# A change to a kernel

A Trainium2 kernel in raw Bass. Each change is traced through the code before it is run; then its result is given, and at the end why.

## The inputs

From the reference program:

~~~python
D_MODEL = 1024
BATCH = 1
SEQ = 256
DEPTH = 2
GRID_W = 64
CTX_LEN = 256
N_MIXERS = 2
N_ATTN_LAYERS = (DEPTH + 1) // 2
N_POOL_LAYERS = DEPTH // 2
N_MOD = 6
N_HEADS = 8
HEAD_DIM = 64
V_DIM = 2 * HEAD_DIM
ROPE_THETA = 10000.0
Q_BLOCK = 128
POOL_WINDOWS = (2, 4, 8, 16)
N_POOL_GROUPS = 4
POOL_GROUP_DIM = D_MODEL // N_POOL_GROUPS
N_EXPERTS = 32
N_EXPERT_GROUPS = 4
EXPERTS_PER_GROUP = N_EXPERTS // N_EXPERT_GROUPS
TOP_K = 2
D_EXPERT = D_MODEL // 2
MOE_BLOCK = 256
NORM_EPS = 1e-6
kernel_name = 'hybrid_diffattn_pool_moe_dit'
_drawn_inputs = setup_inputs
def setup_inputs(seed: int = 0) -> dict:
    key = jax.random.key(seed)
    ks = jax.random.split(key, 26)
    f32 = jnp.float32
    D = D_MODEL
    G = POOL_GROUP_DIM
    def nrm(k, shape, scale):
        return jax.random.normal(k, shape, f32) * scale
    return {
        'x': nrm(ks[0], (BATCH, SEQ, D), 1.0),
        'c': nrm(ks[1], (BATCH, D), 1.0),
        'ctx': nrm(ks[2], (BATCH, CTX_LEN, D), 1.0),
        'c_ctx': nrm(ks[3], (D,), 1.0),
        'ada_w': nrm(ks[4], (DEPTH, D, N_MOD * D), 0.5 * D ** -0.5),
        'ada_b': nrm(ks[5], (DEPTH, N_MOD * D), 0.01),
        'norm1_g': 1.0 + nrm(ks[6], (DEPTH, D), 0.05),
        'norm2_g': 1.0 + nrm(ks[7], (DEPTH, D), 0.05),
        'attn_w_in': nrm(ks[8], (N_ATTN_LAYERS, D, 3 * D), D ** -0.5),
        'attn_w_out': nrm(ks[9], (N_ATTN_LAYERS, N_HEADS * V_DIM, D), (N_HEADS * V_DIM) ** -0.5),
        'attn_q_gain': 1.0 + nrm(ks[10], (N_ATTN_LAYERS, HEAD_DIM), 0.05),
        'attn_k_gain': 1.0 + nrm(ks[11], (N_ATTN_LAYERS, HEAD_DIM), 0.05),
        'attn_lq1': nrm(ks[12], (N_ATTN_LAYERS, HEAD_DIM), 0.1),
        'attn_lk1': nrm(ks[13], (N_ATTN_LAYERS, HEAD_DIM), 0.1),
        'attn_lq2': nrm(ks[14], (N_ATTN_LAYERS, HEAD_DIM), 0.1),
        'attn_lk2': nrm(ks[15], (N_ATTN_LAYERS, HEAD_DIM), 0.1),
        'attn_sub_gain': 1.0 + nrm(ks[16], (N_ATTN_LAYERS, V_DIM), 0.05),
        'pool_w_in': nrm(ks[17], (N_POOL_LAYERS, D, D), D ** -0.5),
        'pool_w_group': nrm(ks[18], (N_POOL_LAYERS, N_POOL_GROUPS, G, G), G ** -0.5),
        'pool_scale': 1.0 + nrm(ks[19], (N_POOL_LAYERS, D), 0.1),
        'pool_w_out': nrm(ks[20], (N_POOL_LAYERS, D, D), D ** -0.5),
        'router_w': nrm(ks[21], (D, N_EXPERTS), D ** -0.5),
        'router_b': nrm(ks[22], (N_EXPERTS,), 0.01),
        'moe_w_gate': nrm(ks[23], (DEPTH, N_EXPERTS, D, D_EXPERT), D ** -0.5),
        'moe_w_up': nrm(ks[24], (DEPTH, N_EXPERTS, D, D_EXPERT), D ** -0.5),
        'moe_w_down': nrm(ks[25], (DEPTH, N_EXPERTS, D_EXPERT, D), D_EXPERT ** -0.5),
    }
def setup_inputs(seed=0):
    import zlib
    import numpy as np
    out = dict(_drawn_inputs(seed))
    spreads = {}
    factors = {'attn_q_gain': 5.665, 'attn_lq2': 8.0, 'router_b': 3.139}
    for name, (base, spread) in spreads.items():
        noise = np.random.default_rng([zlib.crc32(name.encode()), seed]).standard_normal(out[name].shape)
        drawn = base * np.exp(spread * noise) if base else spread * noise
        out[name] = jnp.asarray(drawn.astype(out[name].dtype))
    for name, factor in factors.items():
        out[name] = (out[name] * factor).astype(out[name].dtype)
    return out
~~~

## The kernel

This version passes the check below. Parts that the changes do not touch are left out, as marked.

~~~python
import math
from contextlib import ExitStack
import numpy as np
import concourse.bass as bass
from concourse import mybir
F32 = mybir.dt.float32
BF16 = mybir.dt.bfloat16
I32 = mybir.dt.int32
ALU = mybir.AluOpType
ACT = mybir.ActivationFunctionType
AX = mybir.AxisListType.X
P = 128
D = 1024
KC = D // P
SEQ = 256
NT = SEQ // P
HEADS, HD = 8, 64
EPS = 1e-6
LAM_INIT = 0.8 - 0.6 * math.exp(-0.3 * 0)
SCALE = HD ** -0.5
NE, NG, PER_G = 32, 4, 8
# ... lines 22 to 43 stand in the diff
N_VEC = V_ADA + 64
R_QG, R_KG, R_LQ, R_RB = 0, 64, 128, 384
N_ROW = 416
# ... lines 47 to 53 left out
def constants():
    c = np.zeros((P, N_CONST_D), np.float32)
    r = np.arange(P)
    c[:, C_ID:C_ID + P] = np.eye(P)
# ... lines 58 to 70 stand in the diff
    t = np.arange(SEQ)
    ar = (t // 64).astype(np.float32)[:, None] * inv
    ac = (t % 64).astype(np.float32)[:, None] * inv
# ... lines 74 to 79 left out
def program(nc, x_d, ctx_d, ada_w, ada_b, w_in, w_out, pool_in, pool_grp, pool_out, router_w,
            w_gate, w_up, w_down, vec_d, row_d, const_d, rope_d, inv_n_d, out_d):
    stack = ExitStack()
    with stack:
        def sb(name, n, dt=F32):
            return stack.enter_context(nc.sbuf_tensor(name, [P, n], dt))
        def sem(name):
# ... lines 87 to 95 stand in the diff
        rope_g = sb("rope_g", 4 * 2 * HD)
        ccols = sb("ccols", KC * 32)
# ... lines 98 to 100 left out
        ov_info = sb("ov_info", 8, I32)
        PS = stack.enter_context(nc.psum_tensor("PS", [P, 8, 512], F32))
        def bank(i, n=1):
            return PS[:, i, :] if n == 1 else PS[:, i:i + n, :].rearrange("p b n -> p (b n)")
        ident = const[:, C_ID:C_ID + P]
# ... lines 106 to 112 left out
        work = 28672
# ... lines 114 to 120 left out
        xn0 = ring[:, work + 5120:work + 7168].rearrange("p (t d) -> p t d", t=NT)
        rope_raw = ring[:, work + 7168:work + 7424].rearrange("p (a t d) -> p a t d", a=2, t=NT)
# ... lines 123 to 128 stand in the diff
        wmix = ring[:, work + 3072:work + 4096].rearrange("p (b n) -> p b n", b=2)
        wT = ring[:, work + 4096:work + 5120].rearrange("p (b c n) -> p b c n", b=2, c=4)
# ... lines 131 to 139 stand in the diff
        slot = [ring[:, 12288 * i:12288 * (i + 1)] for i in range(3)]
# ... lines 141 to 162 stand in the diff
        def t2(ap):
            return ap.rearrange("p (t e) -> p t e", t=NT)
# ... lines 165 to 174 left out
        ssn, msn = stat[:, 12:14], stat[:, 14:16]
# ... lines 176 to 183 left out
        def col(l, what):
            c = 32 * l + 8 * what
            return cols[:, c:c + 8]
# ... lines 187 to 191 left out
        rw_in, bias0_in, bias1_in = sem("rw_in"), sem("bias0_in"), sem("bias1_in")
        unit_in = [[sem(f"unit_in_{u}_{half}") for half in range(2)] for u in range(3)]
        w_in_s = {n: sem(f"w{n}_in") for n in "vqo"}
        chain = sem("chain")
        zeroed, minus_half, silu_c, lam_sum, lam_exp = (sem(n) for n in ("zeroed", "minus_half", "silu_c", "lam_sum", "lam_exp"))
        ss_ready, ms_ready, pow_done, xn0_ready = (sem(n) for n in ("ss_ready", "ms_ready", "pow_done", "xn0_ready"))
        mod_mm, mod_raw, mod_fin, mod_used, ada_acc = (sem(n) for n in ("mod_mm", "mod_raw", "mod_fin", "mod_used", "ada_acc"))
        xt_x, xt_c, h_x, h_c = (sem(n) for n in ("xt_x", "xt_c", "h_x", "h_c"))
        proj_done, proj_used, sq_ready, qn_ready, kq_tr, kq_in = (sem(n) for n in ("proj_done", "proj_used", "sq_ready", "qn_ready", "kq_tr", "kq_in"))
        scored, max_ready, exp_done, w_ready, w_tr, wT_ready, pv_done, o_ready, on_ready, o_tr, oT_ready = (
            sem(n) for n in ("scored", "max_ready", "exp_done", "w_ready", "w_tr", "wT_ready", "pv_done", "o_ready", "on_ready", "o_tr", "oT_ready"))
        op_done, x_upd, ssn_ready, xn_ready, nt_tr, h2_v, h2_a = (sem(n) for n in ("op_done", "x_upd", "ssn_ready", "xn_ready", "nt_tr", "h2_v", "h2_a"))
        rt_part, rt_sb, rt_logit, lg_ready, lg_exp, rt_sel, rt_cnt, routed = (sem(n) for n in ("rt_part", "rt_sb", "rt_logit", "lg_ready", "lg_exp", "rt_sel", "rt_cnt", "routed"))
        pin_in, pout_in, invn_in, u_done, up_ready, d_ready, y1_done, y1_ready, po_done = (
            sem(n) for n in ("pin_in", "pout_in", "invn_in", "u_done", "up_ready", "d_ready", "y1_done", "y1_ready", "po_done"))
        diag_in, spread_in, spread_mm = sem("diag_in"), sem("spread_in"), sem("spread_mm")
        out_stored, borders = sem("out_stored"), sem("borders")
        class Layer:
            def __init__(self, l):
                self.l = l
                self.gu_in = [sem(f"gu_in{l}_{i}") for i in range(3)]
# ... lines 213 to 223 stand in the diff
        ov_slot = [L.slot(NE - 1) for L in layers]
        block = stack.enter_context(nc.Block())
        @block.sync
        def _(sp):
            def rows_of(w, c0, n):
                return w.rearrange("(k p) n -> p k n", p=P)[:, :, c0:c0 + n]
            def load_expert(L, e, s, freed=False):
                for part in range(2):
                    if freed:
                        sp.wait_ge((L.gu_half, L.gu_done)[part], e - 2)
                    for a, w in enumerate((w_gate, w_up)):
                        sp.dma_start(gu_w[s][:, a, 4 * part:4 * part + 4, :],
                                     w[L.l, e].rearrange("(p k) f -> p k f", p=P)[:, 4 * part:4 * part + 4, :]
                                     ).then_inc((L.gu_in, L.gu2_in)[part][s], 16)
# ... lines 238 to 289 left out
            for L in layers:
# ... lines 291 to 306 left out
                n_ov = sp.value_load(ov_info[0:1, OVER:OVER + 1], min_val=0, max_val=OVER)
# ... lines 308 to 316 left out
                if L.l == 0:
# ... lines 318 to 320 left out
                    sp.dma_start(TMP[:, 0:1024], inv_n_d[0].partition_broadcast(P)).then_inc(invn_in, 16)
# ... lines 322 to 326 left out
        def _(pool):
            nc.gpsimd.memset(mhalf[:, :], -0.5).then_inc(minus_half, 1)
            pool.wait_ge(minus_half, 1)
            def inverse_root(n, ap):
                pool.wait_ge(ms_ready, n + 1)
                nc.gpsimd.tensor_tensor(ap, ap, mhalf[:, 0:ap.shape[1]], ALU.pow).then_inc(pow_done, 1)
            inverse_root(0, ms0[:, 0:2])
            inverse_root(1, ms0[:, 2:4])
            for n in range(6):
# ... lines 336 to 343 stand in the diff
            def ada_mm(i, u):
                if i == 0:
# ... lines 346 to 348 left out
                for half in range(2):
                    pe.wait_ge(unit_in[u][half], 16 * UNIT_LOADS[u].index(i) + 16)
# ... lines 351 to 501 left out
            def norm_transpose(n):
                pe.wait_ge(xn_ready, 2 * n + 2)
                for k in range(KC):
                    if k >= 4:
                        pe.wait_ge((h2_v, h2_a)[k % 2], 4 * n + (k - 4) // 2 + 1)
                    for t in range(NT):
                        ins = tr(PS[:, 4 + k % 4, P * t:P * t + P], xn[:, t, P * k:P * k + P], ident)
                    ins.then_inc(nt_tr, 1)
# ... lines 510 to 516 stand in the diff
                                 start=c == 0, stop=c == 1)
                ins.then_inc(rt_part, 1)
# ... lines 519 to 524 left out
                chosen = t2(rt(8))
# ... lines 526 to 529 left out
                mm(PS[:, 2, 64:96], ones, chosen[:, 1, :], start=False, stop=True).then_inc(rt_cnt, 1)
            def accumulate_zero(start, done=None):
                z = ccols[:, :].bitcast(BF16)
                for b in range(4):
# ... lines 534 to 555 stand in the diff
            def down(s):
                for c in range(4):
# ... lines 558 to 563 left out
            def combine():
                for t in range(NT):
                    for f in range(2):
# ... lines 567 to 615 stand in the diff
                step(BODY * TURNS, 0, TURNS)
                step(BODY * TURNS + 1, 1, TURNS, last=True)
                n_ov = pe.value_load(ov_info[0:1, OVER:OVER + 1], min_val=0, max_val=OVER)
                s = ov_slot[L.l]
# ... lines 620 to 639 stand in the diff
            route_products(layers[0])
            experts(layers[0])
# ... lines 642 to 672 left out
        def _(act):
            A = nc.scalar.activation
# ... lines 675 to 712 left out
            def kq_copy(m):
                act.wait_ge(kq_tr, m + 1)
                src = bank(2, 2).rearrange("p (h t) -> p h t", h=HEADS)
# ... lines 716 to 720 left out
            def exponentials(u):
# ... lines 722 to 725 left out
                for m in range(2):
                    ins = A(probs[:, b, m, :], bank(4 + 2 * b + m), ACT.Exp, bias=ust(b, 2 + m),
                            scale=SCALE, accum_out=ust(b, 4 + m))
                ins.then_inc(exp_done, 1)
            def outputs(g):
                act.wait_ge(o_tr, g + 1)
                A(oT[:, 4 * (g % 2):4 * (g % 2) + 4, P * (g // 2):P * (g // 2) + P],
                  bank((2, 2, 0, 1)[g]).rearrange("p (j n) -> p j n", j=4), ACT.Identity,
                  scale=vec[:, V_SUB:V_SUB + 1]).then_inc(oT_ready, 1)
            for n in range(10):
# ... lines 736 to 738 left out
                src = bank(4 + 2 * (n % 2), 2)
# ... lines 740 to 761 left out
            for u in range(16):
# ... lines 763 to 771 left out
                    output_copy(u - 1)
                if u in (6, 10, 14):
# ... lines 774 to 781 stand in the diff
                for t in range(NT):
                    act.wait_ge(x_upd, 4 * n + 2 * t + 2)
                    if n or t:
                        act.wait_ge(ssn_ready, 2 * n + t)
                    A(bank(0, 2), x_sb[:, t, :], ACT.Square, accum_out=ssn[:, t:t + 1]).then_inc(ssn_ready, 1)
                for k in range(1, KC, 2):
                    act.wait_ge(nt_tr, 8 * n + k + 1)
                    A(h2T[:, k, :], PS[:, 4 + k % 4, 0:256], ACT.Identity, bias=col(l, what + 1)[:, k:k + 1],
                      scale=col(l, what)[:, k:k + 1]).then_inc(h2_a, 1)
            def route_part(L):
                act.wait_ge(rt_part, L.l + 1)
# ... lines 793 to 852 stand in the diff
                if b < 2:
                    act.wait_ge(borders, 1)
                else:
                    act.wait_ge(d_ready, b // 2)
                nc.scalar.copy(up[:, b % 2, PAD:PAD + SEQ], PS[:, 4 + b % 4, 0:256]).then_inc(up_ready, 1)
            for q in range(8):
                act.wait_ge(y1_done, q + 1)
                A(y1T[:, q, :], PS[:, 4 + q % 4, 0:256], ACT.Identity, scale=vec[:, V_PS + q:V_PS + q + 1]).then_inc(y1_ready, 1)
# ... lines 861 to 863 left out
            for q in range(4):
                t, half = q // 2, slice(512 * (q % 2), 512 * (q % 2) + 512)
                act.wait_ge(x_upd, 12 + q + 1)
                act.dma_start(out_d[0, P * t:P * t + P, half], x_sb[:, t, half]).then_inc(out_stored, 16)
            act.wait_ge(out_stored, 64)
        @block.vector
        def _(dve):
            V = nc.vector
            linked = [0]
            def link(ins):
                linked[0] += 1
                ins.then_inc(chain, 1)
                dve.wait_ge(chain, linked[0])
# ... lines 877 to 891 left out
            for a, r in ((0, R_QG), (2, R_KG)):
# ... lines 893 to 895 left out
                for t in range(NT):
                    to = tab[:, a + 1, t].rearrange("p (q h n) -> p q h n", q=2, h=2)
# ... lines 898 to 905 left out
            def mod_use(i):
# ... lines 907 to 915 left out
                parts = bank(0, 2).rearrange("p (k j m) -> p k j m", k=KC, j=4)
# ... lines 917 to 1064 left out
            def residual(g, first, wait):
                for q in range(4):
# ... lines 1067 to 1069 left out
                    half = slice(512 * (q % 2), 512 * (q % 2) + 512)
                    link(V.tensor_tensor(res_t, bank(first + q), gate_row[g][:, half], ALU.mult))
                    xs = x_sb[:, q // 2, half]
                    V.tensor_tensor(xs, xs, res_t, ALU.add).then_inc(x_upd, 1)
            def norm_part(n, l, what):
                for t in range(NT):
                    dve.wait_ge(ssn_ready, 2 * n + t + 1)
                    dve.wait_ge(x_upd, 4 * n + 2 * t + 2)
                    V.tensor_scalar(msn[:, t:t + 1], ssn[:, t:t + 1], 1.0 / D, EPS, ALU.mult, ALU.add).then_inc(ms_ready, 1)
# ... lines 1079 to 1085 left out
                for k in range(0, KC, 2):
                    dve.wait_ge(nt_tr, 8 * n + k + 1)
                    V.tensor_scalar(h2T[:, k, :], PS[:, 4 + k % 4, 0:256], col(l, what)[:, k:k + 1],
                                    col(l, what + 1)[:, k:k + 1], ALU.mult, ALU.add).then_inc(h2_v, 1)
            def across(ap, n=NE):
                return ap.unsqueeze(2).broadcast_to([P, NT, n])
            def row(c, n, m=NT):
# ... lines 1093 to 1105 stand in the diff
                link(V.reduce_max(mx, pr, AX))
                V.tensor_tensor(pr, pr, across(mx), ALU.subtract).then_inc(lg_ready, 1)
# ... lines 1108 to 1142 left out
                V.tensor_tensor(chosen, oh1, oh2, ALU.add).then_inc(rt_sel, 1)
                link(V.tensor_tensor(v12, v1, v2, ALU.add))
                link(V.reciprocal(v12, v12))
                V.tensor_tensor(gate[:, 0:2], v1, v12, ALU.mult)
# ... lines 1147 to 1155 stand in the diff
                link(V.tensor_tensor_scan(cum, const[:, C_ONES:C_ONES + 32], ov, 0.0, ALU.mult, ALU.add))
                link(V.tensor_tensor(before, cum, ov, ALU.subtract))
# ... lines 1158 to 1161 left out
                    ins = V.tensor_tensor(oh, pd, oh, ALU.mult)
                link(ins)
# ... lines 1164 to 1207 stand in the diff
                        hidden(e + 2)
                with dve.Fori(0, TURNS) as it:
                    for c in range(BODY):
                        step(BODY * it + c, c, it)
# ... lines 1212 to 1226 stand in the diff
                            lower_outputs(0).then_inc(L.ov_dve, 1)
            residual(0, 4, lambda q: dve.wait_ge(op_done, q + 1))
# ... lines 1229 to 1232 left out
            residual(1, 0, lambda q: dve.wait_ge(layers[0].acc_done, q + 1))
# ... lines 1234 to 1255 left out
def kernel(**inputs):
# ... lines 1257 to 1264 left out
    row = np.concatenate([a[n].reshape(-1) for n in ("attn_q_gain", "attn_k_gain", "attn_lq1", "attn_lk1", "attn_lq2",
                                                     "attn_lk2", "router_b")])[None]
    const, rope, inv_n = constants()
# ... lines 1268 to 1275 left out
~~~

## The check

Each version is built for the chip and then run in the instruction-level simulator with its race detector on. The run must end, and the outputs must be finite and agree with the reference within bounds. A version can fail by a data race, a semaphore race, a deadlock, NaN or inf, wrong values, a read of memory that it has not written, or a refusal by the build. The simulator fills memory that was never written with NaN and refuses most reads of bytes that still belong to an earlier tile.

## Change 1, to the kernel above

~~~diff
--- before.py
+++ after.py
@@ -22,22 +22,20 @@
 FF = 512
 SLOTS = 64
 OVER = (2 * SEQ) // (SLOTS + 1)
-GRP = 3
-BODY = 2 * GRP
+PAIR = 2 * SLOTS
+BODY = 6
 TURNS = NE // BODY
-GW = GRP * SLOTS
+HALF = SEQ
 WINDOWS = (2, 4, 8, 16)
 PAD = max(WINDOWS) // 2
 UP = SEQ + 2 * PAD
 C_ID, C_TRI, C_ONES, C_SEL = 0, 128, 256, 384
 C_IOTA = 512
-C_STACK = C_IOTA + GW
+C_STACK = C_IOTA + HALF
 C_W4 = C_STACK + 32
 C_W32 = C_W4 + 4
-C_BASE = C_W32 + 32
-C_DELTA = C_BASE + 32
-C_TILE = C_DELTA + 32
-N_CONST = C_TILE + 8
+C_DELTA = C_W32 + 32
+N_CONST = C_DELTA + 32
 C_DIAG = N_CONST
 N_CONST_D = C_DIAG + 16
 V_C, V_N1, V_N2, V_PS, V_SUB, V_ADA = 0, 16, 32, 48, 56, 57
@@ -58,13 +56,11 @@
     c[:, C_TRI:C_TRI + P] = r[:, None] < r[None, :]
     c[:, C_ONES:C_ONES + P] = 1
     c[::32, C_SEL:C_SEL + P] = 1
-    c[:, C_IOTA:C_IOTA + GW] = np.arange(GW)
+    c[:, C_IOTA:C_IOTA + HALF] = np.arange(HALF)
     c[:, C_STACK:C_STACK + 32] = r[:, None] % 32 == np.arange(32)
     c[:, C_W4:C_W4 + 4] = NG - np.arange(4)
     c[:, C_W32:C_W32 + 32] = NE - np.arange(32)
-    c[:, C_BASE:C_BASE + 32] = SLOTS * np.arange(32)
     c[:, C_DELTA:C_DELTA + 32] = NE * SLOTS - SLOTS - SLOTS * np.arange(32)
-    c[:, C_TILE:C_TILE + 8] = np.arange(8)
     c[:, C_DIAG:C_DIAG + 16] = r[:, None] % 16 == np.arange(16)
     half = HD // 2
     inv = (10000.0 ** (-np.arange(0, half, 2, dtype=np.float32) / half)).astype(np.float32)
@@ -87,9 +83,10 @@
             return stack.enter_context(nc.semaphore(name))
         ring = sb("ring", 36864)
         X = sb("X", 2048)
-        HT = sb("HT", 4096)
-        KT = sb("KT", 4096)
-        QT = sb("QT", 2048)
+        KQH = sb("KQH", 10240)
+        KT = KQH[:, 0:4096]
+        QT = KQH[:, 4096:6144]
+        HT = KQH[:, 6144:10240]
         TMP = sb("TMP", 2048)
         const = sb("const", N_CONST)
         vec = sb("vec", N_VEC)
@@ -123,6 +120,7 @@
         rows = ring[:, work + 7424:work + 7424 + N_ROW]
         lam_t = ring[:, work + 7840:work + 7968]
         diag = ring[:, work + 7968:work + 7984]
+        nt_tmp = ring[:, work + 7984:work + 8016]
         spread_t = rb[:, 0:768].rearrange("p (i b k) -> p i b k", i=6, b=16)
         spread_l = ra[:, 0:768]
         probs = ring[:, work + 1024:work + 3072].rearrange("p (b m n) -> p b m n", b=2, m=2)
@@ -131,9 +129,9 @@
         o_sb = ring[:, work + 5120:work + 6144].rearrange("p (b n) -> p b n", b=8)
         ctx_sb = TMP[:, :].rearrange("p (t d) -> p t d", t=NT)
         hT = HT[:, :].rearrange("p (k t) -> p k t", k=KC)
-        oT = HT[:, 0:2048].rearrange("p (h t) -> p h t", h=HEADS)
-        h2T = HT[:, 0:2048].rearrange("p (k t) -> p k t", k=KC)
-        gate_row = [TMP[:, 0:1024], TMP[:, 1024:2048], HT[:, 2048:3072], HT[:, 3072:4096]]
+        oT = HT[:, 2048:4096].rearrange("p (h t) -> p h t", h=HEADS)
+        h2T = HT[:, 2048:4096].rearrange("p (k t) -> p k t", k=KC)
+        gate_row = [TMP[:, 0:1024], TMP[:, 1024:2048], HT[:, 0:1024], HT[:, 1024:2048]]
         kT = KT[:, :].rearrange("p (h t) -> p h t", h=HEADS)
         qT = QT[:, :].rearrange("p (h t) -> p h t", h=HEADS)
         xn = KT[:, 0:2048].rearrange("p (t d) -> p t d", t=NT)
@@ -141,22 +139,24 @@
         gu_w = [s[:, 0:8192].rearrange("p (a k f) -> p a k f", k=KC, a=2) for s in slot]
         dn_w = [s[:, 8192:12288].rearrange("p (c n) -> p c n", c=4) for s in slot]
         dn_rows = [s[:, 8192:12288].rearrange("p (a b n) -> p a b n", a=2, b=2) for s in slot]
-        xsT = [KT[:, 2048:2048 + KC * GW].rearrange("p (k n) -> p k n", k=KC),
-               QT[:, 0:KC * GW].rearrange("p (k n) -> p k n", k=KC)]
-        silu_sb = KT[:, 3584:3840]
-        h_sb = KT[:, 3840:4096]
-        h_pairs = h_sb.rearrange("p (b q) -> p q b", b=2)
-        res_t = KT[:, 3584:4096]
+        xd0 = 2048
+        dense = KQH[:, xd0:xd0 + 4096].rearrange("p (k n) -> p k n", k=KC)
+        xw = [KT[:, 512 * b:512 * b + 512].rearrange("p (k n) -> p k n", k=KC) for b in range(2)]
+        res_t = QT[:, 0:512]
         rw = QT[:, 1536:1792].rearrange("p (k e) -> p k e", k=KC)
         part_lg = QT[:, 1792:2048]
-        sg = HT[:, 0:768].rearrange("p (t n) -> p t n", t=NT)
-        s01 = HT[:, 768:1152].rearrange("p (t n) -> p t n", t=NT)
-        t_sb = HT[:, 1152:1664]
-        part = [rope_g[:, 0:384].rearrange("p (t n) -> p t n", t=NT), HT[:, 1664:2048].rearrange("p (t n) -> p t n", t=NT)]
+        sg = HT[:, 2048:2304].rearrange("p (t n) -> p t n", t=NT)
+        t_sb = HT[:, 2560:3072]
+        silu_sb = HT[:, 3072:3328]
+        h_sb = HT[:, 3328:3584]
+        h_pairs = h_sb.rearrange("p (b q) -> p q b", b=2)
+        picked = HT[:, 3584:4096].rearrange("p (t n) -> p t n", t=NT)
+        part = [rope_g[:, 256 * a:256 * a + 256].rearrange("p (t n) -> p t n", t=NT) for a in range(2)]
+        part_d = rope_g[:, :].rearrange("p (t n) -> p t n", t=NT)
         y_sb = TMP[:, 0:1024]
-        route = sb("route", 16)
-        pos, gate, pcur = (route[:, 4 * i:4 * i + 4] for i in range(3))
-        nt_tmp = sb("nt_tmp", 32)
+        route = sb("route", 20)
+        pos, gate, pcur, dpos, dpos2 = (route[:, 4 * i:4 * i + 4] for i in range(5))
+        first_slot = HT[:, 2304:2304 + NE + 8].bitcast(I32)
         mhalf = sb("mhalf", 16)
         def rt(i, n=64):
             return TMP[:, 64 * i:64 * i + n]
@@ -213,11 +213,11 @@
                 self.gu2_in = [sem(f"gu2_in{l}_{i}") for i in range(3)]
                 self.gu_half = sem(f"gu_half{l}")
                 self.dn_in = [sem(f"dn_in{l}_{i}") for i in range(3)]
-                (self.shifted, self.parts, self.sg_done, self.s_ready, self.xg_done, self.xs_done, self.gu_done,
+                (self.slots_known, self.picked, self.chosen, self.sg_ready, self.xg_done, self.xs_v, self.xs_a, self.xw_ready, self.gu_done,
                  self.silu_done, self.h_ready, self.tr_done, self.t_ready, self.dn_done, self.y_v, self.y_a, self.acc_done) = (
-                    sem(f"{n}{l}") for n in ("shifted", "parts", "sg_done", "s_ready", "xg_done", "xs_done", "gu_done",
+                    sem(f"{n}{l}") for n in ("slots_known", "picked", "chosen", "sg_ready", "xg_done", "xs_v", "xs_a", "xw_ready", "gu_done",
                                              "silu_done", "h_ready", "tr_done", "t_ready", "dn_done", "y_v", "y_a", "acc_done"))
-                self.ov_in, self.ov_pe, self.ov_act, self.ov_dve = (sem(f"ov_{n}{l}") for n in ("in", "pe", "act", "dve"))
+                self.ov_in, self.ov_pe, self.ov_act, self.ov_dve, self.ov_xw = (sem(f"ov_{n}{l}") for n in ("in", "pe", "act", "dve", "xw"))
             def slot(self, e):
                 return (e + self.l) % 3
         layers = [Layer(0), Layer(1)]
@@ -336,8 +336,36 @@
                 inverse_root(2 + n, msk)
             for g in range(4):
                 inverse_root(8 + g, oms[:, 4 * g:4 * g + 4])
-            for n in range(6):
+            def windows(L):
+                def window(e, b):
+                    slot0 = pool.value_load(first_slot[0:1, e:e + 1] if isinstance(e, int) else first_slot[0:1, bass.ds(e, 1)],
+                                            min_val=0, max_val=2 * SEQ)
+                    return nc.gpsimd.tensor_copy(xw[b], KQH[:, bass.ds(slot0 + xd0, 4096)].rearrange("p (k n) -> p k n", k=KC)[:, :, 0:SLOTS])
+                pool.wait_ge(L.slots_known, 1)
+                pool.wait_ge(L.xs_v, 8)
+                pool.wait_ge(L.xs_a, 8)
+                for e in (1, 2):
+                    window(e, e % 2).then_inc(L.xw_ready, 1)
+                with pool.Fori(0, (NE - 3) // 2) as it:
+                    for c in range(2):
+                        pool.wait_ge(L.gu_done, 2 * it + (2 + c))
+                        window(2 * it + (3 + c), (3 + c) % 2).then_inc(L.xw_ready, 1)
+                pool.wait_ge(L.gu_done, NE - 2)
+                window(NE - 1, (NE - 1) % 2).then_inc(L.xw_ready, 1)
+                pool.wait_ge(routed, L.l + 1)
+                n_ov = pool.value_load(ov_info[0:1, OVER:OVER + 1], min_val=0, max_val=OVER)
+                with pool.If(n_ov > 0):
+                    pool.wait_ge(L.gu_done, NE)
+                    with pool.Fori(0, OVER) as i:
+                        with pool.If(i < n_ov):
+                            pool.wait_ge(L.dn_done, NE + i)
+                            window(i + NE, 0).then_inc(L.ov_xw, 1)
+            inverse_root(12, msn[:, 0:1])
+            inverse_root(13, msn[:, 1:2])
+            windows(layers[0])
+            for n in range(2, 6):
                 inverse_root(12 + n, msn[:, n % 2:n % 2 + 1])
+            windows(layers[1])
         @block.tensor
         def _(pe):
             mm, tr = nc.tensor.matmul, nc.tensor.transpose
@@ -510,7 +538,7 @@
                 pe.wait_ge(h2_v, 4 * n + 4)
                 pe.wait_ge(h2_a, 4 * n + 4)
             def route_products(L):
-                pe.wait_ge(rw_in, 16)
+                pe.wait_ge(rw_in, 16 * (L.l + 1))
                 for c in range(2):
                     for j in range(4):
                         ins = mm(PS[32 * j:32 * j + 32, 0, 0:256], rw[:, 2 * j + c, :], h2T[:, 2 * j + c, :],
@@ -534,22 +562,22 @@
                     ins = mm(bank(b), z[:, 0:128], z[:, :], start=start, stop=not start, skip_group_check=True)
                     if done:
                         ins.then_inc(done, 1)
-            def gather(k0, n, dst):
-                for c in range(2):
-                    for t in range(NT):
-                        ins = mm(PS[:, dst, GW * c:GW * c + n], xn[:, t, P * (k0 + c):P * (k0 + c) + P], s01[:, t, 0:n],
-                                 start=t == 0, stop=t == NT - 1)
+            def gather(half, k):
+                b = 4 + k % 4 if half == 0 else (7, 3)[k % 2]
+                for t in range(NT):
+                    ins = mm(PS[:, b, 0:HALF], xn[:, t, P * k:P * k + P], picked[:, t, :],
+                             start=t == 0, stop=t == NT - 1)
                 return ins
-            def gate_up(s, xs, j, ks):
+            def gate_up(s, xs, ks):
                 for k in ks:
                     for f in range(2):
-                        ins = mm(PS[64 * f:64 * f + 64, 4, :], xs[:, k, SLOTS * j:SLOTS * j + SLOTS],
+                        ins = mm(PS[64 * f:64 * f + 64, 4, :], xs[:, k, 0:SLOTS],
                                  gu_w[s][:, :, k, 256 * f:256 * f + 256], start=k == 0, stop=k == KC - 1)
                 return ins
-            def transposes(first):
-                if first is not None:
+            def transposes(s2):
+                if s2 is not None:
                     for t in range(NT):
-                        tr(PS[:, 5, P * t:P * t + P], sg[:, t, first:first + P], ident)
+                        tr(PS[:, 5, P * t:P * t + P], s2[:, t, :], ident)
                 for c in range(2):
                     ins = tr(PS[:, 5, 256 + P * c:256 + P * c + P], h_sb[:, P * c:P * c + P], ident)
                 return ins
@@ -567,49 +595,48 @@
                         mm(bank(2 * t + f), t_sb[:, P * t:P * t + P], y_sb[:, 512 * f:512 * f + 512], start=False, stop=False,
                            skip_group_check=True)
             def experts(L):
-                pe.wait_ge(L.s_ready, 1)
-                for r in range(4):
-                    if r >= 2:
-                        pe.wait_ge(L.xs_done, r - 1)
-                    gather(2 * r, GW, 7 - r % 2).then_inc(L.xg_done, 1)
-                pe.wait_ge(routed, L.l + 1)
+                pe.wait_ge(L.picked, 1)
+                for k in range(KC):
+                    if k >= 4:
+                        pe.wait_ge((L.xs_v, L.xs_a)[k % 2], (k - 4) // 2 + 1)
+                    gather(0, k).then_inc(L.xg_done, 1)
+                pe.wait_ge(L.gu_in[L.slot(0)], 32)
+                pe.wait_ge(L.xs_v, 4)
+                pe.wait_ge(L.xs_a, 4)
+                gate_up(L.slot(0), dense, range(4)).then_inc(L.gu_half, 1)
+                pe.wait_ge(L.gu2_in[L.slot(0)], 32)
+                gate_up(L.slot(0), dense, range(4, KC)).then_inc(L.gu_done, 1)
+                pe.wait_ge(L.picked, 2)
+                for k in range(KC):
+                    if k >= 2:
+                        pe.wait_ge((L.xs_v, L.xs_a)[k % 2], 4 + k // 2)
+                    gather(1, k).then_inc(L.xg_done, 1)
+                pe.wait_ge(L.sg_ready, 1)
+                pe.wait_ge(L.xs_a, 8)
                 accumulate_zero(True)
-                pe.wait_ge(L.gu_in[L.slot(0)], 32)
-                pe.wait_ge(L.xs_done, 4)
-                gate_up(L.slot(0), xsT[0], 0, range(4)).then_inc(L.gu_half, 1)
-                pe.wait_ge(L.gu2_in[L.slot(0)], 32)
-                gate_up(L.slot(0), xsT[0], 0, range(4, KC)).then_inc(L.gu_done, 1)
                 def step(e, c, it, last=False):
-                    j, n = c % GRP, c + 1
+                    n = c + 1
                     pe.wait_ge(L.h_ready, e + 1)
-                    transposes(None if c % 2 else SLOTS * c).then_inc(L.tr_done, 1)
+                    if c % 2 == 0:
+                        pe.wait_ge(L.sg_ready, 3 * it + (c // 2 + 1))
+                    transposes(None if c % 2 else sg).then_inc(L.tr_done, 1)
                     if not last:
                         pe.wait_ge(L.gu_in[L.slot(n)], (2 * it + n // 3) * 32 + 32)
-                        if n % GRP == 0:
-                            pe.wait_ge(L.xs_done, (2 * it + n // 3) * 4 + 4)
-                        gate_up(L.slot(n), xsT[n // GRP % 2], n % GRP, range(4)).then_inc(L.gu_half, 1)
+                        pe.wait_ge(L.xw_ready, e + 1)
+                        gate_up(L.slot(n), xw[n % 2], range(4)).then_inc(L.gu_half, 1)
                     pe.wait_ge(L.t_ready, e + 1)
                     pe.wait_ge(L.dn_in[L.slot(c)], (2 * it + c // 3) * 16 + 16)
                     if c % 2:
                         pe.wait_ge(L.y_v, e)
                         pe.wait_ge(L.y_a, e)
                     down(L.slot(c)).then_inc(L.dn_done, 1)
-                    more = not last and c < BODY and j < 2 and not isinstance(it, int)
-                    if more:
-                        if j == 0:
-                            pe.wait_ge(L.s_ready, 2 * it + c // 3 + 2)
-                        pe.wait_ge(L.xs_done, (2 * it + c // 3) * 4 + 4 + 2 * j)
-                        gather(4 * j, GW, 7).then_inc(L.xg_done, 1)
                     if not last:
                         pe.wait_ge(L.gu2_in[L.slot(n)], (2 * it + n // 3) * 32 + 32)
-                        gate_up(L.slot(n), xsT[n // GRP % 2], n % GRP, range(4, KC)).then_inc(L.gu_done, 1)
+                        gate_up(L.slot(n), xw[n % 2], range(4, KC)).then_inc(L.gu_done, 1)
                     if c % 2:
                         pe.wait_ge(L.y_v, e + 1)
                         pe.wait_ge(L.y_a, e + 1)
                         combine()
-                    if more:
-                        pe.wait_ge(L.xs_done, (2 * it + c // 3) * 4 + 5 + 2 * j)
-                        gather(4 * j + 2, GW, 7).then_inc(L.xg_done, 1)
                 with pe.Fori(0, TURNS) as it:
                     for c in range(BODY):
                         step(BODY * it + c, c, it)
@@ -620,20 +647,15 @@
                 with pe.If(n_ov > 0):
                     with pe.Fori(0, OVER) as i:
                         with pe.If(i < n_ov):
-                            pe.wait_ge(L.ov_dve, 6 * i + 4)
-                            for r in range(4):
-                                if r:
-                                    pe.wait_ge(L.ov_act, 7 * i + r)
-                                gather(2 * r, SLOTS, 7).then_inc(L.ov_pe, 1)
-                            pe.wait_ge(L.ov_act, 7 * i + 4)
+                            pe.wait_ge(L.ov_xw, i + 1)
                             pe.wait_ge(L.ov_in, 48 * i + 48)
-                            gate_up(s, xsT[1], 0, range(KC)).then_inc(L.ov_pe, 1)
-                            pe.wait_ge(L.ov_dve, 6 * i + 5)
-                            transposes(GW).then_inc(L.ov_pe, 1)
-                            pe.wait_ge(L.ov_act, 7 * i + 6)
+                            gate_up(s, xw[0], range(KC)).then_inc(L.ov_pe, 1)
+                            pe.wait_ge(L.ov_dve, 5 * i + 4)
+                            transposes(sg).then_inc(L.ov_pe, 1)
+                            pe.wait_ge(L.ov_act, 3 * i + 2)
                             down(s).then_inc(L.dn_done, 1)
-                            pe.wait_ge(L.ov_dve, 6 * i + 6)
-                            pe.wait_ge(L.ov_act, 7 * i + 7)
+                            pe.wait_ge(L.ov_dve, 5 * i + 5)
+                            pe.wait_ge(L.ov_act, 3 * i + 3)
                             combine()
                 accumulate_zero(False, L.acc_done)
             norm_transpose(0)
@@ -774,8 +796,10 @@
                     outputs((u - 6) // 4)
             output_copy(15)
             outputs(3)
+            def load_router():
+                act.dma_start(rw, router_w.rearrange("(p k) e -> p k e", p=P)).then_inc(rw_in, 16)
             act.wait_ge(scored, 16)
-            act.dma_start(rw, router_w.rearrange("(p k) e -> p k e", p=P)).then_inc(rw_in, 16)
+            load_router()
             act.wait_ge(oT_ready, 4)
             act.wait_ge(mod_used, 12)
             def norm_part(n, l, what):
@@ -793,60 +817,51 @@
                 nc.scalar.copy(part_lg, PS[:, 0, 0:256]).then_inc(rt_sb, 1)
                 act.wait_ge(lg_ready, L.l + 1)
                 A(rt(0), rt(0), ACT.Exp).then_inc(lg_exp, 1)
-            def spread(L, xs, k0, n, src):
-                for c in range(2):
-                    k = k0 + c
-                    ins = A(xs[:, k, 0:n], PS[:, src, GW * c:GW * c + n], ACT.Identity,
-                            bias=col(L.l, 3)[:, k:k + 1], scale=col(L.l, 2)[:, k:k + 1])
-                return ins
+            def spread(L, half, k):
+                b = 4 + k % 4 if half == 0 else (7, 3)[k % 2]
+                act.wait_ge(L.xg_done, 8 * half + k + 1)
+                A(dense[:, k, HALF * half:HALF * half + HALF], PS[:, b, 0:HALF], ACT.Identity,
+                  bias=col(L.l, 3)[:, k:k + 1], scale=col(L.l, 2)[:, k:k + 1]).then_inc(L.xs_a, 1)
             def upper_outputs(second):
                 return nc.scalar.copy(y_sb[64 * second:64 * second + 64, 512:1024], PS[64:128, 6, :])
             def experts(L):
-                for r in range(4):
-                    act.wait_ge(L.xg_done, r + 1)
-                    spread(L, xsT[0], 2 * r, GW, 7 - r % 2).then_inc(L.xs_done, 1)
+                for k in range(1, KC, 2):
+                    spread(L, 0, k)
                 act.wait_ge(L.gu_done, 1)
                 A(silu_sb, PS[:, 4, 0:256], ACT.Silu).then_inc(L.silu_done, 1)
-                def step(e, c, it, last=False):
-                    j = c % GRP
+                for k in range(1, KC, 2):
+                    spread(L, 1, k)
+                def step(e, c, last=False):
                     act.wait_ge(L.tr_done, e + 1)
                     a = 256 * (c % 2)
                     nc.scalar.copy(t_sb[:, a:512], PS[:, 5, a:512]).then_inc(L.t_ready, 1)
                     act.wait_ge(L.dn_done, e + 1)
                     upper_outputs(c % 2).then_inc(L.y_a, 1)
-                    more = not isinstance(it, int) and j < 2
-                    if more:
-                        act.wait_ge(L.xg_done, (2 * it + c // 3) * 4 + 5 + 2 * j)
-                        spread(L, xsT[(c // 3 + 1) % 2], 4 * j, GW, 7).then_inc(L.xs_done, 1)
                     if not last:
                         act.wait_ge(L.gu_done, e + 2)
                         act.wait_ge(L.h_ready, e + 1)
                         A(silu_sb, PS[:, 4, 0:256], ACT.Silu).then_inc(L.silu_done, 1)
-                    if more:
-                        act.wait_ge(L.xg_done, (2 * it + c // 3) * 4 + 6 + 2 * j)
-                        spread(L, xsT[(c // 3 + 1) % 2], 4 * j + 2, GW, 7).then_inc(L.xs_done, 1)
                 with act.Fori(0, TURNS) as it:
                     for c in range(BODY):
-                        step(BODY * it + c, c, it)
-                step(BODY * TURNS, 0, TURNS)
-                step(BODY * TURNS + 1, 1, TURNS, last=True)
+                        step(BODY * it + c, c)
+                step(BODY * TURNS, 0)
+                step(BODY * TURNS + 1, 1, last=True)
                 act.wait_ge(routed, L.l + 1)
                 n_ov = act.value_load(ov_info[0:1, OVER:OVER + 1], min_val=0, max_val=OVER)
                 with act.If(n_ov > 0):
                     with act.Fori(0, OVER) as i:
                         with act.If(i < n_ov):
-                            for r in range(4):
-                                act.wait_ge(L.ov_pe, 6 * i + r + 1)
-                                spread(L, xsT[1], 2 * r, SLOTS, 7).then_inc(L.ov_act, 1)
-                            act.wait_ge(L.ov_pe, 6 * i + 5)
+                            act.wait_ge(L.ov_pe, 2 * i + 1)
                             A(silu_sb, PS[:, 4, 0:256], ACT.Silu).then_inc(L.ov_act, 1)
-                            act.wait_ge(L.ov_pe, 6 * i + 6)
+                            act.wait_ge(L.ov_pe, 2 * i + 2)
                             nc.scalar.copy(t_sb, bank(5)).then_inc(L.ov_act, 1)
                             act.wait_ge(L.dn_done, NE + i + 1)
                             upper_outputs(0).then_inc(L.ov_act, 1)
             norm_part(0, 0, 2)
             route_part(layers[0])
             experts(layers[0])
+            act.wait_ge(layers[0].acc_done, 4)
+            load_router()
             norm_part(1, 1, 0)
             for b in range(8):
                 act.wait_ge(u_done, b + 1)
@@ -1093,13 +1108,13 @@
                 return const[:, c:c + n].unsqueeze(1).broadcast_to([P, m, n])
             def routing(L):
                 pr, pm, t, oh1, oh2, srt = (t2(rt(i)) for i in range(6))
-                chosen, pd = t2(rt(8)), t2(rt(9))
+                chosen, td = t2(rt(8)), t2(rt(9))
                 sm = rt(10, 64)
                 mx, z, tm, v1, v2, v12 = (sm[:, 2 * i:2 * i + 2] for i in range(6))
                 gs, gt = sm[:, 16:24].rearrange("p (t g) -> p t g", t=NT), sm[:, 24:32].rearrange("p (t g) -> p t g", t=NT)
                 gsel, gm1 = sm[:, 32:40].rearrange("p (t g) -> p t g", t=NT), sm[:, 40:48].rearrange("p (t g) -> p t g", t=NT)
-                ov, cum, before = rt(11, 32), rt(11, 64)[:, 32:64], rt(12, 32)
-                late, tile_e, cnt = rt(12, 64)[:, 32:64], rt(7, 8), rt(6)[:, 0:32]
+                cnt = rt(6)[:, 0:32]
+                dcum, dsel_all, dsel = rt(15, 32), rt(13, 128), (t2(rt(13)), t2(rt(14)))
                 dve.wait_ge(rt_logit, L.l + 1)
                 lg = PS[:, 1, 0:64].rearrange("p (t e) -> p t e", t=NT)
                 link(V.tensor_tensor(pr, lg, rbias[:, :].unsqueeze(1).broadcast_to([P, NT, NE]), ALU.add))
@@ -1147,9 +1162,31 @@
                 link(V.tensor_tensor(gate[:, 2:4], v2, v12, ALU.mult))
                 dve.wait_ge(rt_cnt, L.l + 1)
                 ranks = PS[:, 2, 0:64].rearrange("p (t e) -> p t e", t=NT)
-                V.tensor_tensor(t, ranks, row(C_BASE, NE), ALU.add)
+                link(V.tensor_copy(cnt, PS[:, 2, 64:96]))
+                link(V.tensor_tensor_scan(dcum, const[:, C_ONES:C_ONES + 32], cnt, 0.0, ALU.mult, ALU.add))
+                link(V.tensor_tensor(dstart, dcum, cnt, ALU.subtract))
+                link(V.tensor_tensor(td, ranks, dstart.unsqueeze(1).broadcast_to([P, NT, NE]), ALU.add))
+                for oh, to in ((oh1, dsel[0]), (oh2, dsel[1])):
+                    ins = V.tensor_tensor(to, td, oh, ALU.mult)
+                link(ins)
+                link(V.reduce_sum(dpos, dsel_all.rearrange("p (a e) -> p a e", e=NE), AX))
+            dstart = rt(15)[:, 32:64]
+            def pick(at):
+                for t in range(NT):
+                    ins = V.tensor_scalar(part_d[:, t, :], const[:, C_IOTA:C_IOTA + HALF], at[:, t:t + 1], None, ALU.is_equal)
+                link(ins)
+                for t in range(NT):
+                    ins = V.scalar_tensor_tensor(picked[:, t, :], const[:, C_IOTA:C_IOTA + HALF], at[:, 2 + t:3 + t], part_d[:, t, :],
+                                                 ALU.is_equal, ALU.add)
+                return ins
+            def positions(L):
+                pd, late, tile_e, cnt = t2(rt(9)), rt(12, 64)[:, 32:64], rt(7, 8), rt(6)[:, 0:32]
+                oh1, oh2, t = t2(rt(3)), t2(rt(4)), t2(rt(2))
+                ov, cum, before = rt(11, 32), rt(11, 64)[:, 32:64], rt(12, 32)
+                ranks = PS[:, 2, 0:64].rearrange("p (t e) -> p t e", t=NT)
+                V.tensor_copy(first_slot[:, 0:NE], dstart).then_inc(L.slots_known, 1)
+                V.scalar_tensor_tensor(t, row(C_IOTA, NE), float(SLOTS), ranks, ALU.mult, ALU.add)
                 V.tensor_scalar(pd, ranks, SLOTS - 0.5, None, ALU.is_ge)
-                link(V.tensor_copy(cnt, PS[:, 2, 64:96]))
                 link(V.tensor_scalar(ov, cnt, SLOTS + 0.5, None, ALU.is_ge))
                 for n in range(2, SEQ // SLOTS):
                     link(V.scalar_tensor_tensor(ov, cnt, SLOTS * n + 0.5, ov, ALU.is_ge, ALU.add))
@@ -1164,44 +1201,66 @@
                 link(V.reduce_sum(pos, rt(3, 128).rearrange("p (a e) -> p a e", e=NE), AX))
                 link(V.tensor_copy(pcur, pos))
             def overflow_tiles(L):
-                cum, tile_e = rt(11, 64)[:, 32:64], rt(7, 8)
+                ov, cum, before, tile_e = rt(5, 32), rt(11, 64)[:, 32:64], rt(12, 32), rt(7, 8)
                 cmp = rt(0, 7 * 32).rearrange("p (i e) -> p i e", i=OVER)
-                link(V.tensor_tensor(cmp, cum.unsqueeze(1).broadcast_to([P, OVER, NE]),
-                                     const[:, C_TILE:C_TILE + OVER].unsqueeze(2).broadcast_to([P, OVER, NE]), ALU.is_le))
-                link(V.reduce_sum(tile_e[:, 0:OVER], cmp, AX))
+                cmp2 = rt(8, 7 * 32).rearrange("p (i e) -> p i e", i=OVER)
+                tile_s = rt(7, 24)[:, 8:16]
+                wide = [P, OVER, NE]
+                def tiles(c):
+                    return const[:, c:c + OVER].unsqueeze(2).broadcast_to(wide)
+                link(V.scalar_tensor_tensor(ov, before, -float(SLOTS), dstart, ALU.mult, ALU.add))
+                V.tensor_tensor(cmp2, before.unsqueeze(1).broadcast_to(wide), tiles(C_IOTA), ALU.is_le)
+                link(V.tensor_tensor(cmp, cum.unsqueeze(1).broadcast_to(wide), tiles(C_IOTA), ALU.is_le))
+                V.reduce_sum(tile_e[:, 0:OVER], cmp, AX)
+                link(V.tensor_tensor(cmp2, cmp2, cmp, ALU.subtract))
+                link(V.tensor_tensor(cmp2, cmp2, ov.unsqueeze(1).broadcast_to(wide), ALU.mult))
+                link(V.reduce_sum(tile_s[:, 0:OVER], cmp2, AX))
+                link(V.scalar_tensor_tensor(tile_s[:, 0:OVER], const[:, C_IOTA:C_IOTA + OVER], float(SLOTS), tile_s[:, 0:OVER], ALU.mult, ALU.add))
+                link(V.tensor_scalar(tile_s[:, 0:OVER], tile_s[:, 0:OVER], float(SLOTS), 2.0 * SEQ, ALU.add, ALU.min))
+                V.tensor_copy(first_slot[:, NE:NE + OVER], tile_s[:, 0:OVER])
                 link(V.tensor_copy(tile_e[:, OVER:OVER + 1], cum[:, NE - 1:NE]))
                 V.tensor_copy(ov_info[:, :], tile_e[:, 0:8]).then_inc(routed, 1)
                 dve.wait_ge(routed, L.l + 1)
-            def choose(n, g, parts, whole, binary, before=None):
-                if before is not None:
-                    dve.wait_ge(*before)
+            def choose(n, g, done, count, ready):
                 for a in range(2):
                     for t in range(NT):
                         i = 2 * a + t
                         ins = V.tensor_scalar(part[a][:, t, 0:n], const[:, C_IOTA:C_IOTA + n], pcur[:, i:i + 1],
                                               gate[:, i:i + 1], ALU.is_equal, ALU.mult)
-                ins.then_inc(parts[0], 1)
-                dve.wait_ge(*parts)
-                V.tensor_tensor(g, part[0][:, :, 0:n], part[1][:, :, 0:n], ALU.add).then_inc(whole[0], 1)
-                dve.wait_ge(*whole)
-                V.tensor_scalar(s01[:, :, 0:n], g, 0.0, None, ALU.is_gt).then_inc(binary, 1)
+                ins.then_inc(done, 1)
+                dve.wait_ge(done, count)
+                V.tensor_tensor(g, part[0][:, :, 0:n], part[1][:, :, 0:n], ALU.add).then_inc(ready, 1)
+            def spread_v(L, half, k):
+                b = 4 + k % 4 if half == 0 else (7, 3)[k % 2]
+                dve.wait_ge(L.xg_done, 8 * half + k + 1)
+                V.tensor_scalar(dense[:, k, HALF * half:HALF * half + HALF], PS[:, b, 0:HALF],
+                                col(L.l, 2)[:, k:k + 1], col(L.l, 3)[:, k:k + 1], ALU.mult, ALU.add).then_inc(L.xs_v, 1)
             def lower_outputs(second):
                 return V.tensor_copy(y_sb[64 * second:64 * second + 64, 0:512], PS[0:64, 6, :])
             def experts(L):
-                choose(GW, sg[:, :, 0:GW], (L.parts, 1), (L.sg_done, 1), L.s_ready)
-                overflow_tiles(L)
+                pick(dpos).then_inc(L.picked, 1)
+                link(V.tensor_scalar(dpos2, dpos, -float(HALF), None, ALU.add))
+                for k in range(0, KC, 2):
+                    spread_v(L, 0, k)
+                dve.wait_ge(L.xg_done, KC)
+                pick(dpos2).then_inc(L.picked, 1)
+                positions(L)
+                choose(PAIR, sg, L.chosen, 1, L.sg_ready)
                 def hidden(n):
                     dve.wait_ge(L.silu_done, n)
                     V.tensor_tensor(h_pairs, silu_sb.rearrange("p (q b) -> p q b", b=2),
                                     PS[:, 4, 256:512].rearrange("p (q b) -> p q b", b=2), ALU.mult).then_inc(L.h_ready, 1)
                 hidden(1)
+                for k in range(0, KC, 2):
+                    spread_v(L, 1, k)
+                overflow_tiles(L)
                 def step(e, c, it, last=False):
-                    if not isinstance(it, int) and c % GRP == 0:
-                        g = 2 * it + c // 3 + 1
-                        V.tensor_scalar(pcur, pcur, -float(GW), None, ALU.add).then_inc(L.shifted, 1)
-                        dve.wait_ge(L.shifted, g)
-                        b = (c // 3 + 1) % 2 * GW
-                        choose(GW, sg[:, :, b:b + GW], (L.parts, g + 1), (L.sg_done, g + 1), L.s_ready, (L.s_ready, g))
+                    if c % 2 == 0 and not isinstance(it, int):
+                        V.tensor_scalar(pcur, pcur, -float(PAIR), None, ALU.add).then_inc(L.chosen, 1)
+                        g = 3 * it + c // 2
+                        dve.wait_ge(L.chosen, 2 * g + 2)
+                        dve.wait_ge(L.tr_done, e + 1)
+                        choose(PAIR, sg, L.chosen, 2 * g + 3, L.sg_ready)
                     dve.wait_ge(L.dn_done, e + 1)
                     lower_outputs(c % 2).then_inc(L.y_v, 1)
                     if not last:
@@ -1212,15 +1271,15 @@
                 step(BODY * TURNS, 0, TURNS)
                 step(BODY * TURNS + 1, 1, TURNS, last=True)
                 link(V.tensor_scalar(pcur, pos, -float(NE * SLOTS - SLOTS), None, ALU.add))
-                link(V.memset(sg[:, :, GW + SLOTS:GW + P], 0.0))
+                link(V.memset(sg[:, :, SLOTS:PAIR], 0.0))
                 n_ov = dve.value_load(ov_info[0:1, OVER:OVER + 1], min_val=0, max_val=OVER)
                 with dve.If(n_ov > 0):
                     with dve.Fori(0, OVER) as i:
                         with dve.If(i < n_ov):
                             V.tensor_scalar(pcur, pcur, -float(SLOTS), None, ALU.add).then_inc(L.ov_dve, 1)
-                            dve.wait_ge(L.ov_dve, 6 * i + 1)
-                            choose(SLOTS, sg[:, :, GW:GW + SLOTS], (L.ov_dve, 6 * i + 2), (L.ov_dve, 6 * i + 3), L.ov_dve)
-                            dve.wait_ge(L.ov_act, 7 * i + 5)
+                            dve.wait_ge(L.ov_dve, 5 * i + 1)
+                            choose(SLOTS, sg[:, :, 0:SLOTS], L.ov_dve, 5 * i + 2, L.ov_dve)
+                            dve.wait_ge(L.ov_act, 3 * i + 1)
                             V.tensor_tensor(h_pairs, silu_sb.rearrange("p (q b) -> p q b", b=2),
                                     PS[:, 4, 256:512].rearrange("p (q b) -> p q b", b=2), ALU.mult).then_inc(L.ov_dve, 1)
                             dve.wait_ge(L.dn_done, NE + i + 1)
~~~

### Trace

1. The diff, in order.
- Constants: `PAIR` = 128, `HALF` = 256. `C_BASE` and `C_TILE` go.
- `KQH` holds KT 0:4096, QT 4096:6144, HT 6144:10240. oT/h2T move to HT 2048:4096, gate rows 2 and 3 to HT 0:2048.
- New views: `dense`, `xw`, `picked`, `part_d`, `first_slot`; `sg` moves to HT 2048:2304. `res_t` moves to QT. `route` gains dpos and dpos2.
- Semaphores: `slots_known`, `picked`, `chosen`, `sg_ready`, `xs_v`, `xs_a`, `xw_ready`, `ov_xw`.
- Pool: `windows` between inverse roots 13 and 14, and after 17.
- PE: router wait 16*(l+1), gathers by half (banks 4..7, then 7/3). The wait on `routed` goes.
- ACT: second router load, odd-k spreads, new steps.
- DVE: dense positions, `pick`, `positions`, later `overflow_tiles`, even-k spreads, `choose` per pair, overflow counts 5i/3i.

2. Space and overlays. `dense` is KQH 2048:6144, clear of `xn` at 0:2048. `xw` is KT 0:1024, inside `xn`. Does a window overwrite `xn` under a gather? Pool waits `xs_v` 8 and `xs_a` 8, which follow all 16 gathers. In HT, sg is 2048:2304, first_slot 2304:2344, t_sb 2560:3072, silu 3072:3328, h 3328:3584 and picked 3584:4096, all disjoint. `part` fills rope_g's 512 exactly.

3. Window bounds. slot0 is at most 512, so the slice ends at 512+2048+4096 = 6656, below 10240. For k=7 and slot0=512 it reads HT[0:64], which is gate_row[2]. Is that written? HT[0:64] held hT, and ACT waits `mod_used` 12 before the MoE. The surplus columns are finite and meet zero columns of sg. The writes of gate_row[2] are in omitted lines; nothing printed makes them late.

4. Gather banks. Half 0, k=4 waits `xs_v` 1 for bank 4; k=7 waits `xs_a` 2 for bank 7. Expert 0's gate_up on bank 4 waits both counts at 4. Half 1, k=2 waits `xs_v` 5 and k=3 waits `xs_a` 5; k=6 waits `xs_v` 7. `picked` is rewritten only after `dve.wait_ge(L.xg_done, KC)`. Bank 2 with ranks is zeroed after `sg_ready` 1, behind `positions`; bank 3 after `xs_a` 8. These close.

5. Window counts. e=1,2 give `xw_ready` 2; the Fori has 14 trips for e=3..30; then 31, total 31. e=3 waits gu_done 2, so expert 1 has finished with xw[1]. The middle trip it=7, c=0 is e=17 and waits 16. The last, e=31, waits 30. PE at e=30 wants `xw_ready` 31. An overflow window waits dn_done 32+i, after the last read of xw[0].

6. `choose` counts. The first leaves chosen=1, sg_ready=1. Step e=0 shifts to 2 and chooses to 3; g=7 waits 16 and 17; g=14 waits 30 and 31, leaving sg_ready 16. PE at e=30 wants 3*5+1 = 16. sg is rewritten only after `tr_done` e+1. In overflow, ov_dve runs shift 1, parts 2, sum 3, h 4, y 5, and PE waits for 4 and 5. No deadlock appears.

7. Dense positions. `dpos` sums four rows in order (a,t), and `pick` uses at[t] and at[2+t], which matches. An overflow tile starts at dstart + 64*(i-before+1), capped at 512. cmp2 is TMP 512:736 and spares cum at 736:768 and before at 768:800. Values are sound if the temporaries stay intact.

8. Who else writes the temporaries? `rt(i)` is TMP[64*i...] and `y_sb = TMP[:, 0:1024]`. `overflow_tiles` reads cum (736:768), before (768:800) and dstart (992:1024), and writes then reads cmp2 (512:736). ACT's `upper_outputs(0)` writes `y_sb[0:64, 512:1024]`, the same bytes on partitions 0..63. What orders the two?

9. Before the change, DVE ran `overflow_tiles` ahead of hidden(1), and PE had `pe.wait_ge(routed, L.l + 1)` ahead of accumulate_zero. Both are gone. DVE order now is choose, hidden(1), four `spread_v` of half 1, then `overflow_tiles`.

10. PE's path to dn_done 1: `sg_ready` 1 (from choose), `xs_a` 8, zeroing, `h_ready` 1 (from hidden(1)), transposes, gu_in, `xw_ready` 1, half a gate_up, `t_ready` 1, dn_in, down. Pool's `xw_ready` 1 needs slots_known, xs_v 8 and xs_a 8. The latest DVE event in this set is xs_v 8, the last spread, directly before `overflow_tiles`. ACT then waits tr_done 1 and dn_done 1 and writes y_sb; its own wait on `routed` stands after step 31.

11. Could the DMA waits close it? gu_in and dn_in are raised by weight loads; the dn load lines are omitted. The printed SP code has no `routed` wait on the first experts' path, and its `value_load` of ov_info comes after the expert loads. `down` takes only the slot; its inner lines are omitted. Nothing printed joins ACT's first y_sb write to the end of `overflow_tiles`. The Trainium skill's overview says that engines run in parallel and synchronize only through semaphores, so being probably later does not order them. ACT is likely later here, as the gate-up matmuls are long, so values probably survive; the access pair stays unordered.

12. Other ov_info readers. PE's value_load has no direct wait, but `y_v` 32 follows DVE's `overflow_tiles`. Pool waits `routed`, and its layer 0 read precedes inverse root 14, which layer 1 needs. These are ordered.

13. Router reload: ACT waits `acc_done` 4 before writing QT 1536:1792. Pool's dense reads precede the gate-ups, so this is ordered. PE waits rw_in 32 in layer 1.

14. Weighing: bounds, banks, counts and values close. The open place is TMP 512:1024, between DVE's `overflow_tiles` and ACT's first `upper_outputs`, in both layers, on every input. A detector that follows semaphore ordering should report it first; only one that goes by observed overlap would let it by. The forecast is a data race on y_sb against the routing temporaries.

Verdict before the run: it fails with a data race (chance of passing: 30 in 100).

### Result

The version failed with a data race.

~~~text
RaceCondition: Single-core race (core 0)
WRITE(TMP) without proper synchronization with prior op READ(TMP) which is DVE instruction #356, but this WRITE is only synchronized with DVE instructions through #355.
Prior Instruction I-4230 : DVE TensorScalarPtr out=[dt.float32@TMP_set+320:[[2048, 128], [1, 32]]] in=[dt.float32@TMP_set+768:[[2048, 128], [1, 32]], -64, dt.float32@TMP_set+992:[[2048, 128], [1, 32]]] op0=AluOpType.mult reverse0=False op1=AluOpType.add reverse1=False apply_transpose=False is_tensor_scalar_addr=False is_scalar_tensor_tensor=True is_tensor_tensor_scan=False negate_second_output=False  update:S[chain]++1
Current Instruction I-3186 : ACT TensorCopy wait:S[dn_done0]>=R[Activation_tmp_3181] out=[dt.float32@TMP_set+512:[[2048, 64], [1, 512]]] in=[dt.float32@PS_set+265216:[[4096, 64], [1, 512]]]  update:S[y_a0]++1
~~~

## Trying a fix

Steps 8 to 11 found this: I-3186 is ACT's `upper_outputs(0)`, waiting only on `dn_done0`; I-4230, DVE #356, opens `overflow_tiles`, reading `TMP` 768 and 992. ACT must wait on `routed` before its steps; a wait there guards the writer directly and leaves PE's early start.

~~~diff
--- before.py
+++ after.py
@@ -832,4 +832,5 @@
                 for k in range(1, KC, 2):
                     spread(L, 1, k)
+                act.wait_ge(routed, L.l + 1)
                 def step(e, c, last=False):
                     act.wait_ge(L.tr_done, e + 1)
~~~

`routed` is raised by the last copy of `overflow_tiles`, so every `y_sb` write by ACT follows all of DVE's routing accesses, in both layers. DVE reaches that copy with nothing ACT does after the new wait: `hidden(1)` needs the first Silu, and the half 1 spreads come earlier. A cycle is therefore unlikely. The main risk is a second fault in left-out lines, such as views of the moved `KQH` regions or of the reloaded router. Chance of passing: 80 in 100.

The patched version passed the check.

The pass confirms that the wait on `routed` ends the race and closes no cycle; the patched version was not run on a chip. The patch cures the fault. It orders more than the race needs: ACT's first `t_sb` copy, which touches no `TMP` bytes, and so the first `down`, also wait for `overflow_tiles`. A PE wait on `routed` before the first `down` would mend it too, so the "must" of the try is too strict.

## Why change 1 failed

The rule that decides: a write must be ordered after the earlier read, and the Trainium skill's overview lets only semaphores order two engines. Before the change, the earlier call of `overflow_tiles` and PE's `routed` wait both protected these bytes. A chip is exposed too: `before` or `dstart` could be overwritten and give wrong overflow tiles. Whether that interleaving occurs on a chip was not run.

The trace in hindsight. The forecast before the run was right. Steps 8 to 11 decided it and hold: the shared bytes TMP 512:1024, the two lost orderings, and `xs_v` 8 as the last DVE event that ACT's write follows.

The counts hold on recounting: 31 windows, `chosen` 31 and `sg_ready` 16 at the last pair, and a slice end of 6656. Step 3 rested on left-out lines for the writes of `gate_row[2]`, and step 11 on left-out lines in `down` and in the `dn_w` loads. Step 11's "values probably survive" is a timing guess that no run shows. The failing run settles step 11's doubt about a hidden order. The patched version keeps the window reads of step 3.

To carry over. When a block that reads or writes scratch columns is moved later, or a semaphore wait on its result is removed, list every other view of those columns and follow each first conflicting access back to the last instruction of the block that touches them. Here the two views that clash are `rt(i)` and `y_sb` over TMP; `ctx_sb` and `gate_row[0]` cover the same columns.
